# A change to a kernel

A Trainium2 kernel in raw Bass. Each change is traced through the code before it is run; then its result is given, and at the end why.

## The inputs

From the reference program:

~~~python
D_MODEL = 1024
BATCH = 1
SEQ = 512
DEPTH = 1
GLA_HEADS = 4
GLA_DK_HEAD = 64
GLA_DV_HEAD = 128
GLA_DK = GLA_HEADS * GLA_DK_HEAD
GLA_DV = GLA_HEADS * GLA_DV_HEAD
GLA_GATE_RANK = 16
GLA_GATE_TAU = 16.0
GLA_CHUNK = 64
SWA_Q_HEADS = 8
SWA_KV_HEADS = 2
SWA_HEAD_DIM = 64
SWA_WINDOW = 128
SWA_BLOCK = 128
SWA_Q_DIM = SWA_Q_HEADS * SWA_HEAD_DIM
SWA_KV_DIM = SWA_KV_HEADS * SWA_HEAD_DIM
POOL_GROUPS = 4
POOL_GROUP_DIM = 128
POOL_DIM = POOL_GROUPS * POOL_GROUP_DIM
POOL_WINDOWS = (2, 4, 8, 16)
N_BRANCHES = 3
D_FF = 2816
CONV_WIDTH = 3
RMS_EPS = 1e-6
SPLIT_SIZES = (GLA_DK, GLA_DK, GLA_DV, GLA_GATE_RANK, GLA_DV,
               SWA_Q_DIM, SWA_KV_DIM, SWA_KV_DIM,
               POOL_DIM,
               N_BRANCHES * D_MODEL)
N_IN = sum(SPLIT_SIZES)
SPLIT_POINTS = tuple(int(v) for v in np.cumsum(SPLIT_SIZES)[:-1])
DEPTH_2 = 2
CHUNK = 64
QBLOCK = 128
N_A = DEPTH_2 // 2
N_B = DEPTH_2 - N_A
FOX_HEADS = 16
FOX_HEAD_DIM = 64
MLA_HEADS = 16
CONV_W = 3
def setup_inputs(seed=0):
    out = dict(first_inputs(seed))
    for name, value in second_inputs(seed + 1).items():
        if name != "x":
            out[name + "_2"] = value
    return out
def setup_inputs(seed=0):
    import zlib
    import numpy as np
    out = dict(_drawn_inputs(seed))
    spreads = {}
    factors = {'gla_b_gate': 2.723,
     'swa_sinks': 6.131,
     'ffn_conv_b': 6.574,
     'fox_norm_2': 8.0,
     'kv_in_norm_2': 8.0,
     'kv_norm_2': 8.0,
     'mla_norm_2': 8.0,
     'q_norm_2': 8.0,
     'ffn_norm_2': 7.84,
     'ffn_conv_b_2': 8.0,
     'final_norm_2': 2.839}
    for name, (base, spread) in spreads.items():
        noise = np.random.default_rng([zlib.crc32(name.encode()), seed]).standard_normal(out[name].shape)
        drawn = base * np.exp(spread * noise) if base else spread * noise
        out[name] = __import__('jax').numpy.asarray(drawn.astype(out[name].dtype))
    for name, factor in factors.items():
        out[name] = (out[name] * factor).astype(out[name].dtype)
    return out
~~~

## The kernel

This version passes the check below. Parts that the changes do not touch are left out, as marked.

~~~python
from contextlib import ExitStack
import numpy as np
import concourse.bass as bass
from concourse import mybir
ALU = mybir.AluOpType
ACT = mybir.ActivationFunctionType
AX = mybir.AxisListType
F32 = mybir.dt.float32
F32R = mybir.dt.float32r
BF16 = mybir.dt.bfloat16
U8 = mybir.dt.uint8
P = 128
T = 512
NT = T // P
D = 1024
KD = D // P
# ... lines 17 to 22 left out
RING = 4
GLA_H, GLA_DK, GLA_CHUNK = 4, 64, 64
# ... lines 25 to 27 left out
PAD = 16
FOX_H = 16
# ... lines 30 to 33 left out
POOL, SWA, GLA = 2, 1, 0
def merge_order():
    first = [("g", POOL, 0), ("g", POOL, 1), ("y", POOL, 0), ("y", POOL, 1), ("g", POOL, 2), ("g", POOL, 3),
             ("y", POOL, 2), ("g", POOL, 4), ("g", POOL, 5), ("y", POOL, 3), ("y", POOL, 4), ("g", POOL, 6),
             ("y", POOL, 5), ("y", POOL, 6), ("g", POOL, 7), ("g", SWA, 0), ("y", POOL, 7),
             ("g", SWA, 1), ("g", SWA, 2), ("g", SWA, 3), ("g", SWA, 4)]
    gates = [("g", SWA, j) for j in range(5, KD)] + [("g", GLA, j) for j in range(KD)]
    out = [("y", SWA, j) for j in range(KD)] + [("y", GLA, j) for j in range(KD)]
    rest = []
# ... lines 43 to 49 left out
NEG = -1e30
ARENA = 112 * 1024
ROWS = ((1, 384, 128), (2, 0, 256), (1, 0, 384), (0, 0, 512))
# ... lines 53 to 60 stand in the diff
    def add(*parts):
        col, out = 0, []
        for group, matrix, first, blocks in parts:
            out.append((group, matrix, first, blocks, col))
            col += blocks * P
        assert col <= SLOT
        chunks.append(out)
    def whole(group, blocks=KD):
        for first in range(0, blocks, BLOCKS):
            add((group, group, first, min(BLOCKS, blocks - first)))
    def tokens(groups, matrix, first, blocks):
        chunks.append([(group, matrix, first, blocks, 0) for group in groups])
    def ffn(f):
        if f == 0:
            for first in range(0, KD, 2):
                add(*((group, group, first, 2) for group in UP0_HEAD))
        for q in range(0 if f else 2, KF):
            whole(f"gate{f}.{q}")
# ... lines 79 to 85 stand in the diff
    for name in ("pu0", "pu1", "pu2", "pu3", "sv", "sq0", "sq1", "sq2", "sq3", "r0", "r1", "r2", "r3"):
        whole(name)
# ... lines 88 to 92 left out
    for half in range(2):
        for k in range(0, KD, 2):
# ... lines 95 to 103 stand in the diff
    for name in ("ckv0", "ckv1", "kr"):
        whole(name)
# ... lines 106 to 121 left out
    for first in range(0, MLA_H, BLOCKS):
# ... lines 123 to 128 left out
CHUNK_PARTS, PARTS, DONE, FREED = [], {}, {}, []
_n = 0
for _chunk in linear_plan():
    for _group, _, _first, _blocks, _col in _chunk:
        _n += 1
        PARTS.setdefault(_group, []).append((len(CHUNK_PARTS), _first, _blocks, _col))
        DONE[_group] = _n
    CHUNK_PARTS.append(_chunk)
    FREED.append(_n)
CHUNKS = len(CHUNK_PARTS)
DRAIN = {_group: _e + 1 for _e, _group in enumerate(sorted(DONE, key=DONE.get))}
def bank_table():
    bank, prior, last, turn = {}, {}, {}, 0
    for group in DRAIN:
        if group in ODD_BANKS:
# ... lines 144 to 148 left out
        bank[group], prior[group] = b, last.get(b, 0)
        last[b] = DRAIN[group]
    return bank, prior
BANK, PRIOR = bank_table()
def chunk_of(group, part=-1):
    return PARTS[group][part][0]
PARAM, _at = {}, 0
for _name, _n in [("mixpre", 8), ("mixpost", 8), ("ffnpre0", 8), ("ffnpost", 8), ("fox", 8), ("ffnpre1", 8),
                  ("kvin", 8), ("mla", 8), ("ffnpre2", 8), ("final", 8), ("kvn", 2), ("qn", 6), ("gla", 4),
                  ("bgate", 2), ("bfox", 1), ("sink", 8), ("pscale", 4),
                  ("conv0", KF * 8), ("conv1", KF * 8), ("conv2", KF * 8)]:
    PARAM[_name] = _at
# ... lines 161 to 167 stand in the diff
def on_chip_model(nc, xT, weights, params, consts, masks16, masks8, gate_up, pool_w, rope, resets, outT):
    with ExitStack() as ctx:
        def sem(name):
            return ctx.enter_context(nc.semaphore(name))
# ... lines 172 to 180 left out
        low = Region((nc.sbuf_base + 31) // 32 * 32)
        hh_at = low.at
        HH = low("HH", [P, KD, T], F32R)
        HL = low("HL", [P, KD, T], F32R)
        WHI = low("WHI", [P, RING, SLOT], F32R)
        raw_at = low.at
        WLO = low("WLO", [P, RING, SLOT], F32R)
# ... lines 188 to 190 left out
        X = keep("X", [P, KD, T])
        PAR = keep("PAR", [P, NPARAM])
        CON = keep("CON", [P, NCONST])
        M16 = keep("M16", [P, 5 * P], BF16)
        poolw_at = keep.at
        POOLW = keep("POOLW", [P, 4, P])
        RSTD = keep("RSTD", [P, T])
        sumsq_at = keep.at
        SUMSQ = keep("SUMSQ", [P, T])
# ... lines 200 to 207 left out
        FT = mix("FT", [P, 18, T])
        GV = mix("GV", [P, NT, 512])
        SV = mix("SV", [P, NT, P])
# ... lines 211 to 217 left out
        F_LOW, F_K, F_Q, F_SK, F_SQ, F_PU, F_R = 0, 1, 3, 5, 6, 10, 14
# ... lines 219 to 221 left out
        RESET = tmp("RESET", [P, 2 * T])
# ... lines 223 to 228 left out
        SALL = tmp("SALL", [P, 2, NCHUNK, P])
        GUP = tmp("GUP", [P, 2 * P])
# ... lines 231 to 235 left out
        def over(name, shape, tensor_at, dt=F32):
            return nc.alloc_sbuf_tensor_at(name, shape, dt, offset=tensor_at)
        def ft_tile(j):
            return ft_at + j * T * 4
        M8F = over("M8F", [P, 7 * P], tmp_at + 24 * 1024)
        M16F = over("M16F", [P, 5 * P], tmp_at + 24 * 1024 + 7 * P * 4)
# ... lines 242 to 267 left out
        ACTL = ffn("ACTL", [P, KF, T], F32R)
        U = ffn("U", [P, 2, 2 + T])
# ... lines 270 to 277 stand in the diff
        FOH = fox("FOH", [P, KD, T], F32R)
        FOL = fox("FOL", [P, KD, T], F32R)
        CUM = fox("CUM", [P, T])
# ... lines 281 to 286 stand in the diff
        LH = mla("LH", [P, LORA_K, T], F32R)
        LL = mla("LL", [P, LORA_K, T], F32R)
# ... lines 289 to 305 left out
        RSTDK = over("RSTDK", [P, T], poolw_at)
# ... lines 307 to 309 left out
        TURNED = nc.alloc_sbuf_tensor_at("TURNED", [P, T], F32, offset=sumsq_at)
# ... lines 311 to 321 left out
        H = (as_tiles(HH), as_tiles(HL))
        H_OF = {"mla": (as_tiles(HMH), as_tiles(HML)), "ffnpre2": (as_tiles(HUH), as_tiles(HUL))}
# ... lines 324 to 330 stand in the diff
        stat_done, ln_done, rstd_done, x_done = sem("stat_done"), sem("ln_done"), sem("rstd_done"), sem("x_done")
        col_done, col_read = sem("col_done"), sem("col_read")
        g_l, g_z, g_act, g_dve = sem("g_l"), sem("g_z"), sem("g_act"), sem("g_dve")
        g_ex, g_dec, g_lev, g_s, g_sel = sem("g_ex"), sem("g_dec"), sem("g_lev"), sem("g_s"), sem("g_sel")
        g_kd, g_kt, g_kdt, g_ds, g_st, g_qe = (sem(n) for n in ("g_kd", "g_kt", "g_kdt", "g_ds", "g_st", "g_qe"))
        g_o, g_sq, g_ss, g_ln, g_rg, g_silu, g_r, g_hi = (
            sem(n) for n in ("g_o", "g_sq", "g_ss", "g_ln", "g_rg", "g_silu", "g_r", "g_hi"))
        s_s, s_m, s_e, s_p, s_t, s_turned, s_o, s_hi, s_y, s_dve = (
            sem(n) for n in ("s_s", "s_m", "s_e", "s_p", "s_t", "s_turned", "s_o", "s_hi", "s_y", "s_dve"))
        p_dve, p_d, p_o, p_hi, p_y = (sem(n) for n in ("p_dve", "p_d", "p_o", "p_hi", "p_y"))
        gated, mer_dve, merged, merged_tiles = (sem(n) for n in ("gated", "mer_dve", "merged", "merged_tiles"))
        tap, conv_done, act_done, ffn_dve, acts = (sem(n) for n in ("tap", "conv_done", "act_done", "ffn_dve", "acts"))
        post_dve = sem("post_dve")
# ... lines 344 to 353 stand in the diff
        for k, (site, squares, tiles) in enumerate(
                [("mixpre", 8, 8), ("mixpost", 8, 0), ("ffnpre0", 8, 8), ("ffnpost", 8, 0), ("fox", 8, 8),
# ... lines 356 to 363 left out
        def par(name, at=0, n=1):
            return PAR[:, bass.ds(PARAM[name] + at, n)]
        def con(name, n=1, at=0):
            return CON[:, CONST[name] + at:CONST[name] + at + n]
        ident, ones = con("ident", P), con("ones", P)
        def tile(t, j):
            return t[:, bass.ds(j, 1), :].rearrange("p a n -> p (a n)")
        def chunk_cols(c):
            return max(col + blocks * P for _, _, _, blocks, col in CHUNK_PARTS[c])
        class Steps:
            def __init__(self, eng, s, start=0):
                self.eng, self.s, self.n = eng, s, start
            def __call__(self, ins):
                self.n = self.n + 1
                ins.then_inc(self.s, 1)
                self.eng.wait_ge(self.s, self.n)
# ... lines 380 to 399 stand in the diff
            for j in range(KD):
                sp.wait_ge(out_ready, j + 1)
                sp.dma_start(outT[:, j, :], X[:, j, :]).then_inc(out_done, 16)
            sp.wait_ge(out_done, 16 * KD)
        @block.gpsimd
        def _(pool):
# ... lines 406 to 411 left out
        def _(pe):
# ... lines 413 to 421 left out
            def part(name, at, hi, lo, ready=None, tiles=None):
                c, first, blocks, col = PARTS[name][at]
                begin, end = tiles or (first, first + blocks)
                if begin == 0:
                    bank_free(name)
                chunk_ready(c)
                slot, last = c % RING, at == len(PARTS[name]) - 1
                for k in range(begin, end):
                    n = k - first
                    w = slice(col + n * P, col + (n + 1) * P)
                    if ready:
                        pe.wait_ge(ready[0], ready[1] + k + 1)
                    mm = split_mm(ps[:, BANK[name], :], WHI[:, slot, w], WLO[:, slot, w], hi[k], lo[k],
                                  k == 0, last and n == blocks - 1)
                if end == first + blocks:
                    mm.then_inc(lin_done, 1)
            def group(name, hi, lo, ready=None):
                for at in range(len(PARTS[name])):
                    part(name, at, hi, lo, ready)
            def token_part(name, at, width, hi, lo, last, rows, ready=None):
# ... lines 442 to 446 left out
                for n, r in enumerate(rows):
                    o, q = ps[:, BANK[name], n * width:(n + 1) * width], slice(r * P, (r + 1) * P)
                    for m in range(blocks // per):
# ... lines 450 to 454 left out
                        mm = pe.matmul(o, hi[k][:, q], WLO[:, slot, w], start=False, stop=k == last - 1)
                mm.then_inc(lin_done, 1)
            def stats(site, n):
                pe.wait_ge(sumsq, SQ_AT[site] + n + 2)
                pe.matmul(ps[:, 7, :], ones, SUMSQ[:, :], start=True, stop=True).then_inc(stat_done, 1)
            def h_ready(site):
                pe.wait_ge(h_lo, HH_AT[site] + KD)
            def by_tile(site):
                return h_lo, HH_AT[site]
# ... lines 464 to 472 stand in the diff
                    mm = pe.matmul(ps[:, 7, n:n + 1], RSTD[0:1, n * P:(n + 1) * P], CON[0:1, CONST["ones"]:CONST["ones"] + 1],
                                   start=True, stop=True)
                mm.then_inc(col_done, 1)
# ... lines 476 to 560 left out
            def swa_weigh(n):
                pe.wait_ge(s_turned, 4 * n + 4)
                pe.wait_ge(s_y, n) if n else pe.wait_ge(g_ln, GLA_H)
                for b in range(0 if n else 1, 2):
                    for v in range(2):
                        mm = pe.matmul(ps[v * 64:v * 64 + 64, 6, :], SV[:, n - 1 + b, v * 64:v * 64 + 64],
# ... lines 567 to 570 left out
            def branch(b, j):
                if j == 0:
                    if b == POOL:
                        pe.wait_ge(p_y, 4)
                    elif b == SWA:
                        pe.wait_ge(s_y, NT)
# ... lines 577 to 592 stand in the diff
                for r in range(NT):
                    token_part(f"v.{r}", at, 512, *H, KD, (r,))
            pe.wait_ge(drained, DRAIN["v.3"])
# ... lines 596 to 687 left out
            def causal_scores(B, pairs, full):
                for tiles in BY_BANK:
                    for i in tiles:
                        bank, col, length = ROWS[i]
                        own = ps[:, B + bank, col + i * P:col + (i + 1) * P]
                        for m, (q_, k_) in enumerate(pairs):
                            pe.matmul(ps[:, B + bank, col:col + length], q_[:, i * P:(i + 1) * P], k_[:, 0:length],
                                      start=m == 0, stop=False)
                        mm = pe.matmul(own, M16[:, 0:P], M16[:, full * P:(full + 1) * P], start=False, stop=True)
                    mm.then_inc(a_s, 1)
# ... lines 698 to 708 left out
            def weigh(n, out, turned, values):
                pe.wait_ge(a_pt, n * 3 + 3)
                for j in range(NT):
                    bank, col, length = COLS[j]
                    mm = pe.matmul(out[:, j * P:T], values(j), turned[:, bank * T + col:bank * T + col + length],
                                   start=j == 0, stop=j == NT - 1)
                mm.then_inc(a_o, 1)
            for half in range(2):
                for at in range(NT):
                    for r in range(NT):
                        token_part(f"fv{half}.{r}", at, 512, *H, KD, (r,), None if half else by_tile("fox"))
                if half == 0:
# ... lines 721 to 748 stand in the diff
            group("ckv1", *H)
            group("kr", *H)
# ... lines 751 to 755 left out
            for n in range(NT):
                mm = pe.matmul(ps[:, 7, n:n + 1], RSTDK[0:1, n * P:(n + 1) * P],
# ... lines 758 to 833 left out
        def _(act):
            cast = [0]
            def casts(last):
                for c in range(cast[0], min(last + 1, CHUNKS)):
                    slot, cols = c % RING, chunk_cols(c)
                    act.wait_ge(w_in[slot], 16 * (c // RING + 1))
                    act.activation(WHI[:, slot, 0:cols], RAW[:, slot, 0:cols], ACT.Copy).then_inc(w_hi, 1)
                cast[0] = max(cast[0], last + 1)
            def apart():
                act.sem_inc(waited, 1)
            def product(name):
                act.wait_ge(drained, DRAIN[name])
# ... lines 846 to 851 left out
            def square(j, slot, source, site):
                act.wait_ge(sumsq, j + (SQ_AT[site] + 1))
                apart()
                act.activation(SQ[:, slot, :], source, ACT.Square).then_inc(sq_done, 1)
            def h_tile(j, slot, gain, site, squares=True):
                apart()
                act.activation(H_OF.get(site, H)[0][j], tile(X, j), ACT.Copy, scale=par(gain, j)).then_inc(h_hi, 1)
                if squares:
                    square(j, slot, tile(X, j), site)
            def each_tile(body, n=KD):
# ... lines 862 to 878 stand in the diff
            act.activation(GL[:, :], GL[:, :], ACT.Exp, scale=-1.0).then_inc(g_act, 1)
            act.wait_ge(g_act, 2)
            act.activation(GL[:, :], GL[:, :], ACT.Ln, bias=con("one")).then_inc(g_act, 1)
# ... lines 882 to 1020 left out
            each_tile(lambda j, k: (act.wait_ge(x_done, j + (KD + 1)), h_tile(j, k, "fox", "fox")))
# ... lines 1022 to 1042 left out
            act.activation(FZ[:, 1, :], FZ[:, 1, :], ACT.Ln, bias=con("one")).then_inc(f_act, 1)
            casts(chunk_of("fv1.3") + 3)
# ... lines 1045 to 1065 stand in the diff
                h_tile(j, j % 2, "ffnpre1", "ffnpre1")
            root("ffnpre1", D, RSTD)
# ... lines 1068 to 1123 left out
            def last_pair(p):
# ... lines 1125 to 1129 left out
                casts(chunk_of("mlao.0", 0) + RING)
                mla_out(a)
# ... lines 1132 to 1142 stand in the diff
                mla_pair(p)
            last_pair(MLA_H // 2 - 1)
# ... lines 1145 to 1152 left out
        def _(dve):
# ... lines 1154 to 1160 left out
            def stt(out, a, scalar, b, op0, op1):
                return dve.scalar_tensor_tensor(out, a, scalar, b, op0, op1)
# ... lines 1163 to 1167 left out
            def add_square(j, slot, site):
                dve.wait_ge(sq_done, j + (SQ_AT[site] + 1))
                dve.wait_ge(sumsq, j + (SQ_AT[site] + 2))
                dve.tensor_tensor(SUMSQ[:, :], SUMSQ[:, :], SQ[:, slot, :], ALU.add).then_inc(sumsq, 1)
            def lo_tile(j, gain, site):
                dve.wait_ge(h_hi, j + (HH_AT[site] + 1))
                hi, lo = H_OF.get(site, H)
                stt(lo[j], tile(X, j), par(gain, j), hi[j].bitcast(F32), ALU.mult, ALU.subtract).then_inc(h_lo, 1)
            def scale_known(site):
                dve.wait_ge(rstd_done, STAT_AT[site] + 1)
            def each_tile(body, n=KD):
                for i in range(0, n // 2):
# ... lines 1180 to 1192 stand in the diff
                if factor is None:
                    mul(out, ps[:, BANK[name], :], RSTD[:, :]).then_inc(drained, 1)
                else:
                    stt(out, ps[:, BANK[name], :], factor, RSTD[:, :], ALU.mult, ALU.mult).then_inc(drained, 1)
            def drain_rows(name, out, r, rcol):
                dve.wait_ge(lin_done, DONE[name])
                dve.tensor_scalar(out, ps[:, BANK[name], :], rcol[:, r:r + 1], None, ALU.mult).then_inc(drained, 1)
# ... lines 1200 to 1221 left out
            def operands(level):
# ... lines 1223 to 1226 left out
                mul(KT[:, :], EX[:, :], FT[:, F_K:F_K + 2, :].rearrange("p a t -> p (a t)")).then_inc(g_lev, 1)
# ... lines 1228 to 1231 left out
                operands(level)
            drain("low", FT[:, F_LOW, :])
# ... lines 1234 to 1245 stand in the diff
            dve.wait_ge(g_dve, 1)
            dve.tensor_scalar(GL[:, :], GZ[:, :], 1.0 / 16, None, ALU.mult).then_inc(g_dve, 1)
            dve.wait_ge(g_dve, 2)
            dve.tensor_tensor_scan(BC[:, :], RESET[:, :], GL[:, :], 0.0, ALU.mult, ALU.add).then_inc(g_dve, 1)
# ... lines 1250 to 1313 left out
                steps(mul(b[:, PAD:2 * PAD], a[:, PAD:2 * PAD], con("inv", PAD, g * PAD)))
# ... lines 1315 to 1486 left out
            def row_maxima(n, r, B):
                for b, tiles in enumerate(BY_BANK):
                    dve.wait_ge(a_s, n * 3 + (b + 1))
                    for i in tiles:
                        bank, col, length = ROWS[i]
# ... lines 1492 to 1494 left out
            def normalise(n, r, probs):
# ... lines 1496 to 1498 left out
                for i in range(NT):
                    bank, col, length = ROWS[i]
                    at = probs[:, bank * T + col:bank * T + col + length]
# ... lines 1502 to 1554 stand in the diff
            for j in range(6):
                lo_tile(j, "mla", "mla")
            scale_known("kvin")
            clear_sum("kvn")
            drain("ckv0", CKV[:, 0, :])
# ... lines 1560 to 1571 left out
            def swapped(target, quarters):
                for q in quarters:
                    own, other = slice(32 * q, 32 * q + 32), slice(32 * (q ^ 1), 32 * (q ^ 1) + 32)
                    last = mul(target[other, :], QRS[own, :], CS[own, 1, :])
                return last
# ... lines 1577 to 1601 left out
            def drain_k(n):
                name = f"kn.{n}"
                dve.wait_ge(lin_done, DONE[name])
                mul(KNF[:, n % 2, :], ps[:, BANK[name], :], RSTDK[:, :]).then_inc(drained, 1)
            def key_lo(n):
                dve.wait_ge(k_hi, n + 1)
                return dve.tensor_tensor(KNL[:, n % 2, :], KNF[:, n % 2, :], KNH[:, n % 2, :].bitcast(F32), ALU.subtract)
# ... lines 1609 to 1616 left out
            def rotated(p):
                dve.tensor_tensor(RT[:, :], TURNED[:, :], RT[:, :], ALU.add).then_inc(m_rot, 1)
            def rotated_lo(p):
                dve.wait_ge(rope_hi, p + 1)
                for h in range(2):
                    own, other = slice(64 * h, 64 * h + 64), slice(64 - 64 * h, 128 - 64 * h)
                    dve.tensor_tensor(QRHL[other, h, :], RT[own, :], QRHL[own, h, :].bitcast(F32), ALU.subtract)
# ... lines 1624 to 1627 left out
            def mla_softmax(p):
                for h in range(2):
                    row_maxima(2 * p + h + FOX_H, h, 2 + 3 * h)
                for h in range(2):
                    normalise(2 * p + h + FOX_H, h, MP[:, h, :])
            def mla_pair(p):
# ... lines 1634 to 1649 stand in the diff
                drain_q(b + 2)
                query_lo(b + 2).then_inc(head_ready, 1)
                head_out(b)
# ... lines 1653 to 1667 stand in the diff
                mla_pair(p)
            last = MLA_H // 2 - 1
# ... lines 1670 to 1683 left out
def weight_chunks(i):
    w_in = i["w_in"][0]
    r = np.arange
    at = np.cumsum([0, 256, 256, 512, 16, 512, 512, 128, 128, 512, 3072])
    q, k, v, low, gate_r, sq, sk, sv, pu, gates = at[:10]
# ... lines 1689 to 1707 left out
    fox, dkv, uq, uk, uv = i["w_fox_in_2"][0], i["w_dkv_2"], i["w_uq_2"][0], i["w_uk_2"], i["w_uv_2"]
# ... lines 1709 to 1717 left out
    for f, (up, down) in enumerate([(i["ffn_w_up"][0], i["ffn_w_down"][0]), (i["w_ffn_in_2"][0], i["w_ffn_out_2"][0]),
# ... lines 1719 to 1721 left out
            put(f"val{f}.{n}", up, FF + n * P)
# ... lines 1723 to 1730 stand in the diff
    for j in range(LORA_K):
# ... lines 1732 to 1744 left out
        for _, matrix, first, blocks, col in parts:
            out[c, :, col:col + blocks * P] = m[matrix][:, first * P:(first + blocks) * P]
    return out
def small_parameters(i):
# ... lines 1749 to 1752 left out
    for name, source in [("mixpre", i["norm_mix_pre"]), ("mixpost", i["norm_mix_post"]),
                         ("ffnpre0", i["norm_ffn_pre"]), ("ffnpost", i["norm_ffn_post"]), ("fox", i["fox_norm_2"]),
                         ("ffnpre1", i["ffn_norm_2"][0]), ("kvin", i["kv_in_norm_2"]), ("mla", i["mla_norm_2"]),
                         ("ffnpre2", i["ffn_norm_2"][1]), ("final", i["final_norm_2"]), ("kvn", i["kv_norm_2"]),
# ... lines 1757 to 1764 stand in the diff
        taps = np.concatenate([w, b[None]]).reshape(4, 2, KF, P)
        out[:, PARAM[f"conv{f}"]:PARAM[f"conv{f}"] + KF * 8] = taps.transpose(3, 2, 1, 0).reshape(P, KF * 8)
    return out
def constants():
    con = np.zeros((P, NCONST), np.float32)
    con[:, CONST["ident"]:CONST["ident"] + P] = np.eye(P)
    con[:, CONST["ones"]:CONST["ones"] + P] = 1
    con[:, CONST["eps"]] = EPS
    con[:, CONST["one"]] = 1
# ... lines 1774 to 1781 stand in the diff
    q, k = row[:, None], row[None, :]
    masks16 = np.concatenate([np.eye(P), np.where(k > q, 0, NEG), np.where(k <= q, 0, NEG), np.full((P, P), NEG),
# ... lines 1784 to 1788 left out
    masks8 = np.concatenate(levels, axis=1).astype(np.float32)
    inv = np.float32(10000.0) ** (-np.arange(0, 64, 2, dtype=np.float32) / np.float32(64))
    angle = (np.arange(T, dtype=np.float32)[:, None] * inv[None, :]).astype(np.float32)
    sign = np.where(row % 64 < 32, 1, -1)[:, None]
    rope = np.stack([np.cos(angle).T[row % 32], sign * np.sin(angle).T[row % 32]], axis=1).astype(np.float32)
    resets = np.tile((np.arange(2 * T) % GLA_CHUNK != 0).astype(np.float32), (P, 1))
# ... lines 1795 to 1799 left out
    con, masks16, masks8, rope, resets = constants()
# ... lines 1801 to 1818 left out
~~~

## The check

Each version is built for the chip and then run in the instruction-level simulator with its race detector on. The run must end, and the outputs must be finite and agree with the reference within bounds. A version can fail by a data race, a semaphore race, a deadlock, NaN or inf, wrong values, a read of memory that it has not written, or a refusal by the build. The simulator fills memory that was never written with NaN and refuses most reads of bytes that still belong to an earlier tile. The race detector takes semaphore waits and drains, with what follows from them, as order. Queue order serves between TensorE's matmuls and transposes, except in the row-tile case below; on another engine it does not order a compute instruction's write after an earlier compute instruction's read, whatever the distance. It also counts as data races, when nothing orders them, two engines on one PSUM bank and 32-partition quadrant, reads included; two matmuls from different row tiles of one tiling mode into one bank and quadrant; and two Pool instructions in which different Q7 cores both read or both write the same 16 partitions, the cores being counted from each operand's start partition. A wait on an engine's compute instruction covers its earlier compute instructions. Most reads of SBUF or PSUM bytes last written under another tensor's name are refused, padding included.

## Change 1, to the kernel above

~~~diff
--- before.py
+++ after.py
@@ -53,8 +53,10 @@
 BANK_START = (False, True, True, True)
 BY_BANK = ((3,), (2, 0), (1,))
 COLS = ((0, 0, 512), (1, 0, 384), (2, 0, 256), (1, 384, 128))
+IN_HEAD = ("low", "sk", "k0", "k1")
 UP0_HEAD = ("gate0.0", "val0.0", "gate0.1", "val0.1")
-ODD_BANKS = {"gate0.0": 0, "val0.0": 1, "gate0.1": 2, "val0.1": 3, "gate0.2": 4, "val0.2": 5, "foxf": 0,
+ODD_BANKS = {"low": 0, "sk": 1, "k0": 2, "k1": 3, "q0": 4, "q1": 5,
+             "gate0.0": 0, "val0.0": 1, "gate0.1": 2, "val0.1": 3, "gate0.2": 4, "val0.2": 5, "foxf": 0,
              "fv1.0": 6, "fv1.1": 1, "fv1.2": 2, "fv1.3": 3}
 def linear_plan():
     chunks = []
@@ -79,7 +81,9 @@
             whole(f"val{f}.{q}")
         for j in range(KD):
             whole(f"down{f}.{j}", KF)
-    for name in ("low", "sk", "k0", "k1", "q0", "q1"):
+    for first in range(0, KD, 2):
+        add(*((group, group, first, 2) for group in IN_HEAD))
+    for name in ("q0", "q1"):
         whole(name)
     for k in range(0, KD, 2):
         tokens([f"v.{r}" for r in range(NT)], "v", 4 * k, 8)
@@ -95,9 +99,13 @@
             tokens([f"fv{half}.{r}" for r in range(NT)], f"fv{half}", 4 * k, 8)
         if half == 0:
             whole("foxf")
-    for p in range(FOX_H // 2):
-        whole(f"fq.{p}")
+    whole("fq.0")
+    whole("fk.0")
+    whole("fq.1")
+    for p in range(1, FOX_H // 2):
         whole(f"fk.{p}")
+        if p + 1 < FOX_H // 2:
+            whole(f"fq.{p + 1}")
     for j in range(KD):
         whole(f"foxo.{j}")
     ffn(1)
@@ -161,7 +169,7 @@
     _at += _n
 NPARAM = _at
 CONST, _at = {}, 0
-for _name, _n in [("ident", P), ("ones", P), ("sel", FOX_H), ("eps", 1), ("one", 1), ("inv", 4 * PAD)]:
+for _name, _n in [("ident", P), ("ones", P), ("sel", FOX_H), ("whole", 1), ("rest", 1), ("eps", 1), ("one", 1), ("inv", 4 * PAD)]:
     CONST[_name] = _at
     _at += _n
 NCONST = _at
@@ -270,8 +278,12 @@
         CV = ffn("CV", [P, 2, T])
         fox = Region(arena)
         FV = fox("FV", [P, NT, D])
-        QA = fox("QA", [P, 2, 2, T])
-        KA = fox("KA", [P, 2, 2, T])
+        QAF = over("QAF", [P, 2, 2, 2, T], fox.at)
+        QA = fox("QA", [P, 2, 2, 2, T], F32R)
+        KAF = over("KAF", [P, 2, 2, 2, T], fox.at)
+        KA = fox("KA", [P, 2, 2, 2, T], F32R)
+        QFULL = fox("QFULL", [P, T])
+        KFULL = fox("KFULL", [P, T])
         FP = fox("FP", [P, 2, 5 * 2 * P])
         FPT = fox("FPT", [P, 2, 5 * 2 * P])
         foh_at = fox.at
@@ -281,6 +293,8 @@
         VST = fox("VST", [P, 2, NT, P])
         FZ = nc.alloc_sbuf_tensor_at("FZ", [P, 2, T], F32, offset=foh_at)
         ONES = nc.alloc_sbuf_tensor_at("ONES", [P, T], F32, offset=foh_at + 2 * T * 4)
+        CUMH = over("CUMH", [P, T], foh_at + 3 * T * 4, F32R)
+        CUML = over("CUML", [P, T], foh_at + 4 * T * 4, F32R)
         mla = Region(arena)
         CQH = mla("CQH", [P, QLORA_K, T], F32R)
         CQL = mla("CQL", [P, QLORA_K, T], F32R)
@@ -324,7 +338,8 @@
         ACTS = [(as_tiles(ACTH), as_tiles(ACTL))] * 2 + [(as_tiles(ACTH2), as_tiles(*ACTL2_PARTS))]
         assert max(r.at for r in (mix, tmp, ffn, fox, mla)) <= arena + ARENA
         ps = ctx.enter_context(nc.psum_tensor("ps", [P, 8, T], F32))
-        par_in, w_in, x_in = sem("par_in"), [sem(f"w_in{s}") for s in range(RING)], sem("x_in")
+        par_in, w_in, x_in = sem("par_in"), [sem(f"w_in{s}") for s in range(RING)], [sem(f"x_in{n}") for n in range(KD // 2)]
+        const_in = sem("const_in")
         w_hi, w_lo = sem("w_hi"), sem("w_lo")
         lin_done, drained = sem("lin_done"), sem("drained")
         h_hi, h_lo, sq_done, sumsq, cleared = sem("h_hi"), sem("h_lo"), sem("sq_done"), sem("sumsq"), sem("cleared")
@@ -344,10 +359,11 @@
         a_s, a_m, a_e, a_p, a_t, a_pt, a_o, a_hi, a_rs = (
             sem(n) for n in ("a_s", "a_m", "a_e", "a_p", "a_t", "a_pt", "a_o", "a_hi", "a_rs"))
         f_act, f_dve, f_qk, f_v, f_y = (sem(n) for n in ("f_act", "f_dve", "f_qk", "f_v", "f_y"))
+        fq_hi, fk_hi, f_cum = (sem(n) for n in ("fq_hi", "fk_hi", "f_cum"))
         m_rot, m_dve, lat_hi, lat_done, m_y, cs_in = (
             sem(n) for n in ("m_rot", "m_dve", "lat_hi", "lat_done", "m_y", "cs_in"))
         q_hi, k_hi, kr_hi, rope_hi, head_ready = (sem(n) for n in ("q_hi", "k_hi", "kr_hi", "rope_hi", "head_ready"))
-        waited = sem("waited")
+        waited, warm = sem("waited"), sem("warm")
         out_done, out_ready = sem("out_done"), sem("out_ready")
         SQ_AT, HH_AT, STAT_AT = {}, {}, {}
         n_sq = n_hh = 0
@@ -380,20 +396,24 @@
         block = ctx.enter_context(nc.Block())
         @block.sync
         def _(sp):
-            sp.dma_start(PAR[:, :], params).then_inc(par_in, 16)
-            sp.dma_start(CON[:, :], consts).then_inc(par_in, 16)
-            sp.dma_start(X[:, :, :], xT).then_inc(x_in, 16)
-            sp.dma_start(M16F[:, :], masks16).then_inc(par_in, 16)
-            sp.dma_start(M8F[:, :], masks8).then_inc(par_in, 16)
-            sp.dma_start(POOLW[:, :, :], pool_w).then_inc(par_in, 16)
-            sp.dma_start(GUP[0:16, :], gate_up).then_inc(par_in, 16)
-            sp.dma_start(RESET[:, :], resets).then_inc(par_in, 16)
-            for c in range(CHUNKS):
+            def fetch(c):
                 slot, cols = c % RING, chunk_cols(c)
-                if c >= RING:
-                    sp.wait_ge(lin_done, FREED[c - RING])
                 sp.dma_start(RAW[:, slot, 0:cols],
                              weights[c:c + 1, :, 0:cols].rearrange("a p n -> (a p) n")).then_inc(w_in[slot], 16)
+            sp.dma_start(PAR[:, 0:PARAM["conv0"]], params[:, 0:PARAM["conv0"]]).then_inc(par_in, 16)
+            for n in range(KD // 2):
+                sp.dma_start(X[:, 2 * n:2 * n + 2, :], xT[:, 2 * n:2 * n + 2, :]).then_inc(x_in[n], 16)
+                fetch(n)
+            sp.dma_start(CON[:, :], consts).then_inc(const_in, 16)
+            sp.dma_start(M16F[:, :], masks16).then_inc(const_in, 16)
+            sp.dma_start(M8F[:, :], masks8).then_inc(const_in, 16)
+            sp.dma_start(GUP[0:16, :], gate_up).then_inc(const_in, 16)
+            sp.dma_start(RESET[:, :], resets).then_inc(const_in, 16)
+            sp.dma_start(PAR[:, PARAM["conv0"]:NPARAM], params[:, PARAM["conv0"]:NPARAM]).then_inc(const_in, 16)
+            sp.dma_start(POOLW[:, :, :], pool_w).then_inc(const_in, 16)
+            for c in range(RING, CHUNKS):
+                sp.wait_ge(lin_done, FREED[c - RING])
+                fetch(c)
                 if c == chunk_of("kr"):
                     sp.wait_ge(drained, DRAIN["down1.7"])
                     sp.dma_start(CS[:, :, :], rope).then_inc(cs_in, 16)
@@ -464,9 +484,6 @@
             M_, CQ_, L_ = (as_tiles(MH), as_tiles(ML)), (as_tiles(CQH), as_tiles(CQL)), (as_tiles(LH), as_tiles(LL))
             FO_, MO_ = (as_tiles(FOH), as_tiles(FOL)), (as_tiles(MOH), as_tiles(MOL))
             branches = [(as_tiles(a), as_tiles(b)) for a, b in ((YGH, YGL), (YSH, YSL), (YPH, YPL))]
-            pe.wait_ge(par_in, 7 * 16)
-            stats("mixpre", 8)
-            h_ready("mixpre")
             def by_token_scale(site):
                 pe.wait_ge(rstd_done, STAT_AT[site] + 1)
                 for n in range(NT):
@@ -577,16 +594,17 @@
                     else:
                         pe.wait_ge(g_hi, 4 * GLA_H)
                 group(f"y{b}.{j}", *branches[b])
-            group("low", *H)
-            group("sk", *H)
-            group("k0", *H)
-            group("k1", *H)
-            pe.wait_ge(drained, DRAIN["low"])
+            for at in range(KD // 2):
+                for name in IN_HEAD:
+                    part(name, at, *H, by_tile("mixpre"))
+            pe.wait_ge(const_in, 7 * 16)
+            stats("mixpre", 8)
+            group("q0", *H)
+            group("q1", *H)
+            pe.wait_ge(drained, DRAIN["k1"])
             for a in range(2):
                 mm = pe.matmul(ps[:, 2 + a, :], GUP[0:16, a * P:(a + 1) * P], FT[0:16, F_LOW, :], start=True, stop=True)
             mm.then_inc(g_l, 1)
-            group("q0", *H)
-            group("q1", *H)
             by_token_scale("mixpre")
             pe.wait_ge(g_z, 2)
             for at in range(NT):
@@ -721,28 +739,57 @@
                     stats("fox", 8)
                     group("foxf", *H)
                     by_token_scale("fox")
-            def fox_pair(p, r, project):
+            def fox_scores(p, h):
+                B, r = 2 + 3 * h, p % 2
+                for i in (3, 2, 0, 1):
+                    bank, col, _ = ROWS[i]
+                    pe.matmul(ps[:, B + bank, col + i * P:col + (i + 1) * P], M16[:, 0:P], M16[:, 2 * P:3 * P],
+                              start=BANK_START[i], stop=False, skip_group_check=True)
+                for tiles in BY_BANK:
+                    for i in tiles:
+                        bank, col, length = ROWS[i]
+                        for m in range(2):
+                            mm = pe.matmul(ps[:, B + bank, col:col + length], QA[:, r, h, m, i * P:(i + 1) * P],
+                                           KA[:, r, h, m, 0:length], start=False, stop=m == 1, skip_group_check=True)
+                    mm.then_inc(a_s, 1)
+            def fox_pair(p, r):
                 for h in range(2):
                     pe.wait_ge(f_qk, p + 1)
                     pe.wait_ge(f_v, p + 1)
-                    if h == 0:
+                    if h == 1:
                         pe.wait_ge(f_y, p + 1)
-                    causal_scores(2 + 3 * h, [(QA[:, r, h, :], KA[:, r, h, :])], 2)
-                if project:
-                    group(f"fq.{p + 1}", *H)
+                    fox_scores(p, h)
+                if p + 1 < FOX_H // 2:
+                    group(f"fk.{p + 1}", *H)
+                else:
+                    part("foxo.1", 0, *FO_, (f_y, 1), (0, 4))
                 turn(p * 2, 2, FP[:, 0, :])
-                if project:
-                    group(f"fk.{p + 1}", *H)
                 turn(p * 2 + 1, 5, FP[:, 1, :])
-                for h in range(2):
-                    weigh(p * 2 + h, ps[64 * h:64 * h + 64, 2, :], FPT[:, h, :],
-                          lambda j: VST[:, r, j, 64 * h:64 * h + 64])
+                if p + 2 < FOX_H // 2:
+                    group(f"fq.{p + 2}", *H)
+                elif p + 1 < FOX_H // 2:
+                    part("foxo.0", 0, *FO_, (f_y, 1), (0, p))
+                else:
+                    part("foxo.1", 0, *FO_, (f_y, 1), (4, p))
+                    part("foxo.0", 0, *FO_, None, (p - 1, p))
+                pe.wait_ge(a_pt, p * 6 + 6)
+                for j in range(NT):
+                    bank, col, length = COLS[j]
+                    for h in range(2):
+                        half = slice(64 * h, 64 * h + 64)
+                        mm = pe.matmul(ps[half, 7, j * P:T], VST[:, r, j, half],
+                                       FPT[:, h, bank * T + col:bank * T + col + length],
+                                       start=j == 0, stop=j == NT - 1)
+                mm.then_inc(a_o, 2)
             group("fq.0", *H)
             group("fk.0", *H)
+            group("fq.1", *H)
             for p in range(FOX_H // 2):
-                fox_pair(p, p % 2, p < FOX_H // 2 - 1)
-            for j in range(KD):
-                group(f"foxo.{j}", *FO_, (f_y, 1) if j == 0 else None)
+                fox_pair(p, p % 2)
+            part("foxo.0", 0, *FO_, (f_y, 1), (KD - 1, KD))
+            part("foxo.1", 0, *FO_, None, (KD - 1, KD))
+            for j in range(2, KD):
+                group(f"foxo.{j}", *FO_)
             ffn(1)
             group("ckv0", *H, by_tile("kvin"))
             stats("kvin", 8)
@@ -862,17 +909,23 @@
                 for i in range(0, n // 2):
                     for k in range(2):
                         body(i * 2 + k, k)
-            act.wait_ge(par_in, 16 * 7)
-            act.wait_ge(x_in, 16)
-            for j in range(KD):
-                h_tile(j, j % 2, "mixpre", "mixpre")
-                if j == 1:
-                    casts(3)
+            act.wait_ge(cleared, 1)
+            act.activation(RSTD[:, 0:1], SUMSQ[:, 0:1], ACT.Square).then_inc(warm, 1)
+            act.wait_ge(warm, 1)
+            act.wait_ge(par_in, 16)
+            for n in range(KD // 2):
+                act.wait_ge(x_in[n], 16)
+                for j in (2 * n, 2 * n + 1):
+                    h_tile(j, j % 2, "mixpre", "mixpre", False)
+                casts(n)
+                for j in (2 * n, 2 * n + 1):
+                    square(j, j % 2, tile(X, j), "mixpre")
+            casts(chunk_of("v.0", 0))
             root("mixpre", D, RSTD)
             def gla_level(level):
                 act.wait_ge(g_ex, level)
                 act.activation(EX[:, :], EX[:, :], ACT.Exp).then_inc(g_dec, 1)
-            casts(chunk_of("q1"))
+            casts(chunk_of("v.0", 2))
             act.wait_ge(g_z, 2)
             act.activation(GL[:, :], GZ[:, :], ACT.Abs).then_inc(g_act, 1)
             act.wait_ge(g_act, 1)
@@ -1045,21 +1098,41 @@
             def stage_values(p, r):
                 apart()
                 act.activation(VST[:, r, :, :], FV[:, :, bass.ds(p * P, P)], ACT.Copy).then_inc(f_v, 1)
-            def fox_pair(p, r, last):
-                casts(chunk_of(f"fk.{p}") + RING)
-                if not last:
-                    stage_values(p + 1, 1 - r)
+            def query_parts(p):
+                product(f"fq.{p}")
+                for h in range(2):
+                    half = slice(64 * h, 64 * h + 64)
+                    last = act.activation(QA[half, p % 2, h, :, :], QFULL[half, :].unsqueeze(1).broadcast_to([64, 2, T]),
+                                          ACT.Copy)
+                last.then_inc(fq_hi, 1)
+            def key_parts(p):
+                product(f"fk.{p}")
+                for h in range(2):
+                    half = slice(64 * h, 64 * h + 64)
+                    last = act.activation(KA[half, p % 2, h, 0, :], KFULL[half, :], ACT.Copy)
+                last.then_inc(fk_hi, 1)
+            def fox_pair(p, r):
+                ahead = p + 1 < FOX_H // 2
+                casts(chunk_of(f"fk.{min(p + 1, FOX_H // 2 - 1)}") + RING - 1)
                 for h in range(2):
                     softmax_exp(p * 2 + h, h, 2 + 3 * h, FP[:, h, :])
+                if ahead:
+                    query_parts(p + 1)
+                    key_parts(p + 1)
                 for h in range(2):
                     copy_turned(p * 2 + h, 2 + 3 * h, FPT[:, h, :])
+                if ahead:
+                    casts(chunk_of(f"fk.{p + 1}") + RING)
+                    stage_values(p + 1, 1 - r)
                 act.wait_ge(a_o, p * 2 + 2)
                 apart()
-                act.activation(tile(FOH, p), ps[:, 2, :], ACT.Copy).then_inc(a_hi, 1)
+                act.activation(tile(FOH, p), ps[:, 7, :], ACT.Copy).then_inc(a_hi, 1)
             product("fv1.3")
             stage_values(0, 0)
+            query_parts(0)
+            key_parts(0)
             for p in range(FOX_H // 2):
-                fox_pair(p, p % 2, p == FOX_H // 2 - 1)
+                fox_pair(p, p % 2)
             for j in range(KD):
                 casts(chunk_of(f"foxo.{j}") + 3)
                 product(f"foxo.{j}")
@@ -1132,11 +1205,12 @@
                 casts(chunk_of("mlao.1", 0) + RING)
                 mla_turned(b)
                 mla_out(b)
-            casts(chunk_of("qr.0") + 3)
             key_hi(0)
             key_hi(1)
+            casts(chunk_of("qn.1"))
             rotated_hi(0)
             query_hi(0)
+            casts(chunk_of("qn.1") + 1)
             query_hi(1)
             casts(chunk_of("qn.1") + 3)
             for p in range(MLA_H // 2 - 1):
@@ -1180,13 +1254,16 @@
                     for k in range(2):
                         body(i * 2 + k, k)
             clear_sum("mixpre")
-            dve.wait_ge(par_in, 16 * 7)
+            dve.wait_ge(par_in, 16)
+            for n in range(KD // 2):
+                dve.wait_ge(x_in[n], 16)
+                for j in (2 * n, 2 * n + 1):
+                    lo_tile(j, "mixpre", "mixpre")
+                for j in (2 * n, 2 * n + 1):
+                    add_square(j, j % 2, "mixpre")
+            dve.wait_ge(const_in, 16 * 7)
             dve.tensor_copy(M8[:, :], M8F[:, :])
             dve.tensor_copy(M16[:, :], M16F[:, :])
-            dve.wait_ge(x_in, 16)
-            for j in range(KD):
-                lo_tile(j, "mixpre", "mixpre")
-                add_square(j, j % 2, "mixpre")
             scale_known("mixpre")
             def drain(name, out, factor=None):
                 dve.wait_ge(lin_done, DONE[name])
@@ -1234,12 +1311,12 @@
             drain("sk", FT[:, F_SK, :])
             drain("k0", FT[:, F_K, :])
             drain("k1", FT[:, F_K + 1, :])
+            drain("q0", FT[:, F_Q, :], 0.125)
+            drain("q1", FT[:, F_Q + 1, :], 0.125)
             dve.wait_ge(g_l, 1)
             for a in range(2):
                 dve.tensor_scalar(GZ[:, a * T:(a + 1) * T], ps[:, 2 + a, :], par("bgate", a), None, ALU.add
                                   ).then_inc(g_z, 1)
-            drain("q0", FT[:, F_Q, :], 0.125)
-            drain("q1", FT[:, F_Q + 1, :], 0.125)
             dve.wait_ge(g_act, 3)
             stt(GZ[:, :], GZ[:, :], 0.0, GL[:, :], ALU.min, ALU.subtract).then_inc(g_dve, 1)
             dve.memset(ATT[:, :, :, :], 0.0)
@@ -1502,53 +1579,79 @@
                     last = dve.tensor_scalar(at, at, RS[:, r, i:i + 1], None, ALU.mult)
                 last.then_inc(a_p, 1)
             scale_known("fox")
-            dve.memset(QA[96:128, :, 0, :], 1.0)
-            dve.memset(KA[64:96, :, 0, :], 1.0)
-            dve.memset(QA[32:64, :, 1, :], 1.0)
-            dve.memset(KA[0:32, :, 1, :], 1.0)
-            dve.memset(ONES[:, :], 1.0)
             col_scale(2)
             for r in range(NT):
                 drain_rows(f"fv0.{r}", FV[:, r, 0:512], r, RCOL)
             drain("foxf", FZ[:, 0, :])
             dve.wait_ge(drained, DRAIN["foxf"])
             dve.tensor_scalar(FZ[:, 0, :], FZ[:, 0, :], par("bfox"), None, ALU.add).then_inc(f_dve, 1)
+            dve.memset(ONES[:, :], 1.0)
+            dve.memset(QAF[96:128, :, 0, 0, :], 1.0)
+            dve.memset(KAF[64:96, :, 0, 0, :], 1.0)
+            dve.memset(QAF[32:64, :, 1, 0, :], 1.0)
+            dve.memset(KAF[0:32, :, 1, 0, :], 1.0).then_inc(f_cum, 1)
+            dve.wait_ge(f_cum, 1)
             dve.wait_ge(f_act, 3)
             steps = Steps(dve, f_dve, 1)
             steps(stt(FZ[:, 1, :], FZ[:, 0, :], 0.0, FZ[:, 1, :], ALU.min, ALU.subtract))
             steps(dve.tensor_tensor_scan(CUM[:, :], ONES[:, :], FZ[:, 1, :], 0.0, ALU.mult, ALU.add))
+            cum = Steps(dve, f_cum, 1)
+            cum(dve.tensor_copy(CUMH[:, :], CUM[:, :]))
+            cum(dve.tensor_tensor(CUML[:, :], CUM[:, :], CUMH[:, :].bitcast(F32), ALU.subtract))
+            cum(dve.tensor_scalar(CUM[:, :], CUMH[:, :].bitcast(F32), con("whole"), None, ALU.mult))
+            cum(stt(CUM[:, :], CUML[:, :].bitcast(F32), con("rest"), CUM[:, :], ALU.mult, ALU.add))
             for r in range(NT):
                 drain_rows(f"fv1.{r}", FV[:, r, 512:1024], r, RCOL)
-            def operand(p, r, m, target, factor, rows):
-                name = f"fk.{p}" if m else f"fq.{p}"
-                dve.wait_ge(lin_done, DONE[name])
-                for h in range(2):
-                    half = slice(64 * h, 64 * h + 64)
-                    last = stt(target[half, r, h, :], ps[half, BANK[name], :], factor, RSTD[half, :],
-                               ALU.mult, ALU.mult)
-                last.then_inc(drained, 1)
+            HALVES = (slice(0, 64), slice(64, 128))
+            def decay(p, target, rows):
                 for h in range(2):
                     s = slice(rows[h], rows[h] + 32)
-                    last = dve.tensor_scalar(target[s, r, h, :], CUM[s, :],
+                    last = dve.tensor_scalar(target[s, p % 2, h, 0, :], CUM[s, :],
                                              CON[s, bass.ds(p * 2 + (CONST["sel"] + h), 1)], None, ALU.mult)
-                if m:
-                    last.then_inc(f_qk, 1)
-            def fox_pair(p, r, project):
+                return last
+            def query_rest(p):
+                dve.wait_ge(fq_hi, p + 1)
+                for own, other, h in ((*HALVES, 0), (*HALVES[::-1], 1)):
+                    dve.tensor_tensor(QA[other, p % 2, h, 1, :], QFULL[own, :], QA[own, p % 2, h, 0, :].bitcast(F32),
+                                      ALU.subtract)
+            def key_rest(p):
+                for own, other, h in ((*HALVES, 0), (*HALVES[::-1], 1)):
+                    dve.tensor_copy(KA[other, p % 2, h, 1, :], KFULL[own, :])
+                dve.wait_ge(fk_hi, p + 1)
+                for own, other, h in ((*HALVES, 0), (*HALVES[::-1], 1)):
+                    last = dve.tensor_tensor(KA[own, p % 2, h, 1, :], KFULL[own, :],
+                                             KA[own, p % 2, h, 0, :].bitcast(F32), ALU.subtract)
+                last.then_inc(f_qk, 1)
+            def fox_pair(p, r):
                 row_maxima(p * 2, 0, 2)
                 row_maxima(p * 2 + 1, 1, 5)
                 normalise(p * 2, 0, FP[:, 0, :])
-                if project:
-                    operand(p + 1, 1 - r, 0, QA, 0.125, (64, 0))
                 normalise(p * 2 + 1, 1, FP[:, 1, :])
-                if project:
-                    operand(p + 1, 1 - r, 1, KA, 1.0, (96, 32))
+                if p + 1 < FOX_H // 2:
+                    decay(p + 1, QA, (64, 0))
+                    decay(p + 1, KA, (96, 32))
+                    query_rest(p + 1)
+                    dve.wait_ge(f_qk, p + 1)
+                    drain(f"fk.{p + 1}", KFULL[:, :])
+                    dve.wait_ge(drained, DRAIN[f"fk.{p + 1}"])
+                    key_rest(p + 1)
+                if p + 2 < FOX_H // 2:
+                    dve.wait_ge(f_qk, p + 2)
+                    drain(f"fq.{p + 2}", QFULL[:, :], 0.125)
                 dve.wait_ge(a_hi, p + 1)
-                dve.tensor_tensor(tile(FOL, p), ps[:, 2, :], tile(FOH, p).bitcast(F32), ALU.subtract
+                dve.tensor_tensor(tile(FOL, p), ps[:, 7, :], tile(FOH, p).bitcast(F32), ALU.subtract
                                   ).then_inc(f_y, 1)
-            operand(0, 0, 0, QA, 0.125, (64, 0))
-            operand(0, 0, 1, KA, 1.0, (96, 32))
+            drain("fq.0", QFULL[:, :], 0.125)
+            decay(0, QA, (64, 0))
+            decay(0, KA, (96, 32))
+            query_rest(0)
+            drain("fk.0", KFULL[:, :])
+            dve.wait_ge(drained, DRAIN["fk.0"])
+            key_rest(0)
+            dve.wait_ge(f_qk, 1)
+            drain("fq.1", QFULL[:, :], 0.125)
             for p in range(FOX_H // 2):
-                fox_pair(p, p % 2, p < FOX_H // 2 - 1)
+                fox_pair(p, p % 2)
             into_x("foxo", "ffnpre1", "ffnpre1")
             ffn(1)
             into_x("down1", "kvin", "kvin")
@@ -1634,16 +1737,15 @@
                 a, b = 2 * p, 2 * p + 1
                 mla_softmax(p)
                 drain_rope(p + 1)
-                rope(swapped(TURNED, (0, 1)))
+                rope(swapped(TURNED, range(4)))
+                rotated(p + 1)
                 drain_q(a + 2)
-                rope(swapped(TURNED, (2, 3)))
-                rotated(p + 1)
                 drain_values(p, 0)
-                rotated_lo(p + 1)
                 drain_values(p, 1)
                 drain_k(a + 2)
+                drain_k(b + 2)
+                rotated_lo(p + 1)
                 query_lo(a + 2)
-                drain_k(b + 2)
                 key_lo(a + 2).then_inc(head_ready, 1)
                 key_lo(b + 2)
                 head_out(a)
@@ -1653,15 +1755,15 @@
             scale_known("kvn")
             drain_k(0)
             drain_k(1)
-            key_lo(0)
-            key_lo(1)
             scale_known("qn")
             drain_rope(0)
             rope(swapped(TURNED, range(4)))
             rotated(0)
             drain_q(0)
             rotated_lo(0)
+            key_lo(0)
             query_lo(0).then_inc(head_ready, 1)
+            key_lo(1)
             drain_q(1)
             query_lo(1).then_inc(head_ready, 1)
             for p in range(MLA_H // 2 - 1):
@@ -1723,8 +1825,8 @@
         for j in range(KD):
             put(f"down{f}.{j}", down, j * P)
     gate = np.zeros((D, P), np.float32)
-    for quadrant in range(4):
-        gate[:, quadrant * 32:quadrant * 32 + FOX_H] = fox[:, 3 * D:3 * D + FOX_H]
+    for first in range(0, P, FOX_H):
+        gate[:, first:first + FOX_H] = fox[:, 3 * D:3 * D + FOX_H]
     put("foxf", gate, 0)
     for half in range(2):
         put(f"fv{half}", fox, 2 * D + half * 512, 512)
@@ -1757,8 +1859,8 @@
                          ("qn", i["q_norm_2"]), ("gla", i["gla_norm"]), ("bgate", i["gla_b_gate"]),
                          ("pscale", i["pool_scale"])]:
         put(name, source)
-    for quadrant in range(4):
-        out[quadrant * 32:quadrant * 32 + FOX_H, PARAM["bfox"]] = i["b_fox_f_2"][0]
+    for first in range(0, P, FOX_H):
+        out[first:first + FOX_H, PARAM["bfox"]] = i["b_fox_f_2"][0]
     out[:, PARAM["sink"]:PARAM["sink"] + SWA_H] = i["swa_sinks"][0]
     for f, (w, b) in enumerate([(i["ffn_conv_w"][0], i["ffn_conv_b"][0]), (i["ffn_conv_w_2"][0], i["ffn_conv_b_2"][0]),
                                 (i["ffn_conv_w_2"][1], i["ffn_conv_b_2"][1])]):
@@ -1774,8 +1876,11 @@
     row = np.arange(P)
     for h in range(FOX_H):
         even = h % 2 == 0
-        con[(64 if even else 0) + h, CONST["sel"] + h] = 1
-        con[(96 if even else 32) + h, CONST["sel"] + h] = -1
+        for part in (0, FOX_H):
+            con[(64 if even else 0) + part + h, CONST["sel"] + h] = 1
+            con[(96 if even else 32) + part + h, CONST["sel"] + h] = -1
+    con[:, CONST["whole"]] = row % 32 < FOX_H
+    con[:, CONST["rest"]] = row % 32 >= FOX_H
     for g, w in enumerate(WINDOWS):
         con[:, CONST["inv"] + g * PAD:CONST["inv"] + (g + 1) * PAD] = np.float32(1) / np.minimum(
             np.arange(1, PAD + 1), w).astype(np.float32)
~~~

### Trace

1. Diff in order.
   - IN_HEAD and ODD_BANKS: low, sk, k0, k1 interleaved over four chunks; banks 0 to 5 fixed.
   - Plan: fq/fk order stays fq.0, fk.0, fq.1, fk.1, fq.2 and so on.
   - CONST: whole, rest.
   - Fox region: QAF/QA and KAF/KA share bytes; QFULL, KFULL; CUMH, CUML over FOH.
   - Semaphores: x_in[4], const_in, fq_hi, fk_hi, f_cum, warm.
   - Sync: X and the first four chunks interleaved; constants afterwards.
   - PE: head parts, stats, q0/q1 before the gate product; fox_scores, fox output in bank 7, split foxo parts.
   - ACT: warm-up, per-pair tiles, query_parts, key_parts; MLA casts moved.
   - DVE: matching reorder, f_cum chain, decay, query_rest, key_rest; MLA reorder.
   - Host: gate columns and bias repeated every 16 rows; sel doubled.

2. Start-up. const_in receives CON, M16F, M8F, GUP, RESET, the rest of PAR and POOLW: seven DMAs, 112, which PE and DVE both await. PAR before conv0 is covered by par_in 16. x_in has one semaphore per DMA, so no fill is ambiguous. DVE's `lo_tile` waits h_hi; ACT's `square(0)` follows `casts(0)`, which waits only w_in[0]. Square 2n+1 needs sumsq up to add 2n-1; no cycle. The clear_sum body is left out, so the `cleared` wait cannot be checked beyond its name.

3. Chunk counts. Head chunks are 0..3 with four 2-block parts, 1024 columns as UP0_HEAD has. FREED = 4, 8, 12, 16; q0 is chunk 4 (17), q1 chunk 5 (18), v chunks 6..9. ACT's `casts(chunk_of("v.0", 0))` reaches chunk 6, whose DMA needs lin_done 12, met by head parts before stats. `casts(chunk_of("v.0", 2))` reaches chunk 8 and needs 17: q0, queued before the drain wait. PE matches the order of the plan. No deadlock.

4. Banks at the start. DRAIN is low 1, sk 2, k0 3, k1 4, q0 5, q1 6. The gate product into banks 2 and 3 waits drained 4, after k0 and k1 are read. DVE drains q0, q1 and then waits g_l; PE issued both before it. Closed.

5. Does the warm-up touch live data? It reads SUMSQ column 0 and writes RSTD column 0. The first add to SUMSQ waits for ACT's square, which is behind `wait_ge(warm, 1)`. The later root overwrites RSTD. Closed, given the clear.

6. Fox space, in bytes: FV 16384, QA 16384, KA 16384, QFULL 2048, KFULL 2048, FP 10240, FPT 10240, FOH 16384, FOL 16384, CUM 2048, VST 4096. The sum is 112640 against 114688. CUML ends at foh_at + 5*2048 = 10240, inside FOH. It fits.

7. fox_scores bits. Mask order is 3, 2, 0, 1. Row tile 3 starts bank 0 (relative), 2 starts bank 1, 0 enters bank 1 with start False onto cleared bits, 1 starts bank 2. The Trainium skill's PSUM page says a matmul without first_mm overwrites where the bit is clear and adds where it is set. Mask columns therefore add and the others are overwritten by m=0, then m=1 adds. The sums are sound.

8. Bank 7. Pair p writes its output after `a_pt` p*6+6, when ACT has copied all turned banks 5..7. Next pair's h=1 scores use banks 5, 6, 7 behind f_y p+2, after DVE read bank 7. h=0 uses 2..4, free by a_pt. The two output halves are partitions 0:64 and 64:128, separate quadrants, so each start clears only its own. Closed.

9. Fox handshakes. For p=0 ACT runs exp, then query_parts(1) on drained fq.1, then fq_hi 2; DVE's query_rest(1) waits that, drains fk.1, ACT's key_parts gives fk_hi 2, key_rest gives f_qk 2, then fq.2 is drained. p=3 repeats with fq_hi 5, fk_hi 5, f_qk 5. At p=6 the foxo.0 part covers tiles 0..5, needing f_y 7; at p=7 foxo.1 covers 0..6, needing f_y 8, and foxo.0 adds tile 6. The last tile follows. No cycle.

10. Arithmetic of the split. For h=0, m=0 is q hi by k hi on rows 0:64, decay by ones on 64:96, ones by minus decay on 96:128. m=1 is q hi by k lo on rows 0:64 and q lo by k on 64:128. The values intended are right, including rows 16..31 of each decay quadrant through rest.

11. Who writes every byte of `QA[:, r, h, 0, ...]`, under which name? For h=0: `QA[half, p % 2, h, :, :]` covers 0:64; decay with rows (64, 0) covers 64:96. query_rest writes only m=1. Rows 96:128 of m=0 come only from `dve.memset(QAF[96:128, :, 0, 0, :], 1.0)`.
    For h=1: query_parts covers 64:128, decay 0:32, and rows 32:64 come only from QAF.
    KA is alike: for h=0, key_parts 0:64, decay 96:128, and 64:96 only from `KAF[64:96, :, 0, 0, :]`; for h=1, 0:32 only from KAF.

12. Are QAF and QA one tensor? QAF is made with `over`, a separate `nc.alloc_sbuf_tensor_at` named "QAF"; QA is another name, F32R, on the same bytes. PE reads `QA[:, r, h, m, i * P:(i + 1) * P]` over all 128 partitions. At pair 0, h=0, m=0, i=3, partitions 96:128 were last written as QAF, and KA's 64:96 as KAF. The check refuses such a read. The old code put its memsets on QA and KA themselves. CUMH, by contrast, is written and read under its own name through bitcast. Order is not the trouble: f_cum and f_qk cover the memsets.

13. Remaining places. MLA's TURNED now takes all four quarters before rotated, then drain_q; key_lo still follows drain_k and waits k_hi. PE's key and query consumers wait head_ready; key_lo(1) precedes the second increment. `casts(chunk_of("qn.1"))` is lower than or near the old bound; its chunk numbers are in left-out lines. No failure follows from the print.

14. Forecast. Start-up, bank use, space and handshakes close on the printed lines. The one fault standing is the constant-one rows written under QAF/KAF and read under QA/KA, met by the first fox score matmul on every schedule. The likeliest outcome is a refused read there. The doubt left is how strictly the overlay names are told apart.

Verdict before the run: it reads memory that it has not written, or goes out of bounds (chance of passing: 30 in 100).

### Result

The version read memory that it had not written, or went out of bounds.

~~~text
RuntimeError: Attempt to read data for sbuf tensor QA_127 (id: 84) accessed memory that's potentially conflicting with
  - QAF_126 (line 245, 
~~~

## Trying a fix

Step 12 found this: QA_127 (id 84) is the tensor being read and QAF_126 the conflicting name. Line 245 of the patched file is the `return` in `over`; the message is cut after it. The ones must be written as QA and, alike, KA.

~~~diff
--- before.py
+++ after.py
@@ -279,7 +279,5 @@
         fox = Region(arena)
         FV = fox("FV", [P, NT, D])
-        QAF = over("QAF", [P, 2, 2, 2, T], fox.at)
         QA = fox("QA", [P, 2, 2, 2, T], F32R)
-        KAF = over("KAF", [P, 2, 2, 2, T], fox.at)
         KA = fox("KA", [P, 2, 2, 2, T], F32R)
         QFULL = fox("QFULL", [P, T])
@@ -1586,10 +1584,9 @@
             dve.wait_ge(drained, DRAIN["foxf"])
             dve.tensor_scalar(FZ[:, 0, :], FZ[:, 0, :], par("bfox"), None, ALU.add).then_inc(f_dve, 1)
-            dve.memset(ONES[:, :], 1.0)
-            dve.memset(QAF[96:128, :, 0, 0, :], 1.0)
-            dve.memset(KAF[64:96, :, 0, 0, :], 1.0)
-            dve.memset(QAF[32:64, :, 1, 0, :], 1.0)
-            dve.memset(KAF[0:32, :, 1, 0, :], 1.0).then_inc(f_cum, 1)
+            dve.memset(ONES[:, :], 1.0).then_inc(f_cum, 1)
             dve.wait_ge(f_cum, 1)
+            for target, first, h in ((QA, 96, 0), (KA, 64, 0), (QA, 32, 1), (KA, 0, 1)):
+                rows = slice(first, first + 32)
+                dve.tensor_copy(target[rows, :, h, 0, :], ONES[rows, :].unsqueeze(1).broadcast_to([32, 2, T]))
             dve.wait_ge(f_act, 3)
             steps = Steps(dve, f_dve, 1)
~~~

The same four row blocks, for both values of r, are now written as QA and KA, in F32R. The copies read `ONES` after f_cum 1, and f_qk covers them before the first score; the `cum` count still starts at 1 and no space moves. The broadcast form follows `query_parts`. The remaining risk is a later fault, in the fox or MLA reorder, that this read hid. Chance of passing: 77 in 100.

The patched version passed the check.

The pass confirms that writing the constant rows as `QA` and `KA` ends the refusal and that nothing hidden behind it fails this check; it was not run on a chip. The patch stores the same ones at the same addresses and changes the names under which they are written. It satisfies the naming rule of the check; it mends no fault that the printed code shows for a chip. Given up are four independent memsets, now copies behind `ONES`. The message as printed does not name `KAF`, so the need to change that half rests on the code.

## Why change 1 failed

The deciding rule is in the stated check: most reads of SBUF or PSUM bytes last written under another tensor's name are refused, this read of `QA` among them. Equal addresses and equal values do not matter to it. Before the change the ones were written by memsets on `QA` and `KA` themselves, so writer and reader shared a name.

A chip would likely not be harmed by this pair. By the code, both names cover the same addresses with 4-byte elements, the memsets store 1.0, and they are ordered before the matmuls through `f_cum` and `f_qk`. The failing version on a chip: not run.

The trace in hindsight. Steps 11 and 12 decided it and hold: the first found the rows that only `QAF` and `KAF` write, the second matched them to the naming rule and set ordering aside. The result settles the doubt in step 14 about how strictly overlay names are told apart. Step 14's first score matmul fits the code, but the message as printed does not confirm it. Step 5 rested on the left-out body of `clear_sum`, step 3 on the unprinted `BLOCKS`, and step 13 on left-out chunk numbers and on PE's waits for `head_ready`, which are not printed; the patched version keeps those lines unchanged and passed.

To carry over. When a change gives one SBUF range a second tensor name, list for every partition range of each later read the name under which it was last written; correct bytes and correct waits alone do not satisfy this check.
